# A change to a kernel

A Trainium2 kernel in Tile. Each change is traced through the code before it is run; then its result is given, and at the end why.

## The inputs

From the reference program:

~~~python
D_MODEL = 1024
BATCH = 1
SEQ = 1024
DEPTH = 1
MEM_LEN = 256
N_MLSTM_HEADS = 4
MLSTM_HEAD_DIM = 128
MLSTM_WIDTH = N_MLSTM_HEADS * MLSTM_HEAD_DIM
CONV_WIDTH = 4
MLSTM_CHUNK = 128
N_DIFF_HEADS = 4
DIFF_QK_DIM = 64
DIFF_V_DIM = 2 * DIFF_QK_DIM
DIFF_WIDTH = N_DIFF_HEADS * DIFF_V_DIM
Q_BLOCK = 128
N_MEM_HEADS = 4
MEM_HEAD_DIM = 128
MEM_WIDTH = N_MEM_HEADS * MEM_HEAD_DIM
MIX_WIDTH = MLSTM_WIDTH + DIFF_WIDTH + MEM_WIDTH
IN_WIDTHS = (MLSTM_WIDTH, MLSTM_WIDTH, MLSTM_WIDTH,
             2 * N_DIFF_HEADS * DIFF_QK_DIM, 2 * N_DIFF_HEADS * DIFF_QK_DIM, DIFF_WIDTH, DIFF_WIDTH,
             MEM_WIDTH, MEM_WIDTH)
IN_WIDTH = 4608
NORM_EPS = 1e-6
kernel_name = 'hybrid_mlstm_diffattn_memxattn'
_first_inputs = setup_inputs
_narrow_inputs = setup_inputs
~~~

The reference program's inputs, by name, type and shape:

~~~text
x: float32 [1, 1024, 1024]
mem: float32 [1, 256, 1024]
norm_g: float32 [1, 1024]
w_in: float32 [1, 1024, 4608]
conv_w: float32 [1, 4, 512]
conv_b: float32 [1, 512]
wq_m: float32 [1, 4, 128, 128]
wk_m: float32 [1, 4, 128, 128]
wv_m: float32 [1, 4, 128, 128]
w_if: float32 [1, 1536, 8]
b_if: float32 [1, 8]
mnorm_g: float32 [1, 512]
skip_m: float32 [1, 512]
lam_q1: float32 [1, 64]
lam_k1: float32 [1, 64]
lam_q2: float32 [1, 64]
lam_k2: float32 [1, 64]
dnorm_g: float32 [1, 512]
mem_norm_g: float32 [1, 1024]
w_mem_kv: float32 [1, 1024, 1024]
w_out: float32 [1, 1536, 1024]
final_g: float32 [1024]
~~~

## The kernel

This version passes the check below.

~~~python
from contextlib import ExitStack
import concourse.bass as bass
import concourse.tile as tile
from concourse import mybir
from concourse.masks import make_identity
from concourse._compat import with_exitstack
F32 = mybir.dt.float32
F32R = mybir.dt.float32r
BF16 = mybir.dt.bfloat16
AF = mybir.ActivationFunctionType
ALU = mybir.AluOpType
AX = mybir.AxisListType
P = 128
S = 1024
D = 1024
NB = 8
H = 4
EPS = 1e-6
NEG = -1.0e30
LAM_INIT = 0.2
CS = float(P) ** -0.5
POOL_LO = ("wkm0", "wkm1")
BUFS = {"h": 16, "w": 8, "g": 7, "qk": 11, "vd": 4, "p": 4, "pT": 2, "od": 2}
WIDE = ("qk", "od")
C_XM, C_OM, C_ZM, C_QD, C_KD, C_VD, C_ZD, C_QC, C_ZC = [512 * i for i in range(9)]
@with_exitstack
def hybrid_layer(ctx: ExitStack, tc: tile.TileContext, x, mem, norm_g, w_in, conv_w, conv_b, wq_m, wk_m,
                 wv_m, w_if, b_if, mnorm_g, skip_m, lam_q1, lam_k1, lam_q2, lam_k2, dnorm_g, mem_norm_g,
                 w_mem_kv, w_out, final_g, out):
    nc = tc.nc
    act, dve, pool, pe = nc.scalar, nc.vector, nc.gpsimd, nc.tensor
    load = nc.sync.dma_start
    store = nc.sync.dma_start
    x, mem, w_in, w_mem_kv, w_out, out = x[0], mem[0], w_in[0], w_mem_kv[0], w_out[0], out[0]
    cst = ctx.enter_context(tc.tile_pool(name="cst", bufs=1))
    sm = ctx.enter_context(tc.tile_pool(name="sm", bufs=3))
    ps = ctx.enter_context(tc.tile_pool(name="ps", bufs=2, space=bass.MemoryType.PSUM))
    dr = ctx.enter_context(tc.tile_pool(name="dr", bufs=1, space=bass.MemoryType.DRAM))
    big = ctx.enter_context(tc.tile_pool(name="big", bufs=1))
    def slot(tag, name, dt=F32, n=1024):
        tile_ = big.tile([P, max(n, 1032) if tag in WIDE else n], dt, tag=tag, bufs=BUFS[tag], name=name)
        return tile_[:, :n] if tag in WIDE else tile_
    def half(name):
        return slot("g", name, n=512)
    def pj(name):
        return ps.tile([P, 512], F32, tag="pj", name=name)
    def po(name):
        return ps.tile([P, 512], F32, tag="o", name=name)
    def pbig(name):
        return ps.tile([P, 1024], F32, tag="s", name=name)
    act.preload_act_table_set("natural_log_exp_and_others")
    ident = cst.tile([P, P], F32, name="ident")
    make_identity(nc, ident)
    identb = cst.tile([P, P], BF16, name="identb")
    dve.tensor_copy(out=identb, in_=ident)
    maskb = cst.tile([P, P], BF16, name="maskb")
    dve.memset(maskb, 0.0)
    pool.affine_select(out=maskb, in_=maskb, pattern=[[-1, P]], compare_op=ALU.is_ge, fill=NEG, base=0,
                       channel_multiplier=1)
    mhalf = cst.tile([P, 8], F32, name="mhalf")
    dve.memset(mhalf, -0.5)
    def rsqrt_mean(dst, ssq, n, width, tag):
        t = sm.tile([P, 8], F32, tag="rs", name=f"rs_{tag}")
        dve.tensor_scalar(out=t[:, :width], in0=ssq, scalar1=1.0 / n, scalar2=EPS, op0=ALU.mult, op1=ALU.add)
        pool.tensor_tensor(out=dst, in0=t[:, :width], in1=mhalf[:, :width], op=ALU.pow)
    def split(dst_hi, dst_lo, src):
        act.activation(dst_hi, src, AF.Copy)
        dve.tensor_tensor(out=dst_lo, in0=src, in1=dst_hi.bitcast(F32), op=ALU.subtract)
    def split_w(hi, lo, raw, lo_eng=None):
        pool.tensor_scalar(out=hi, in0=raw, scalar1=1.0, scalar2=0.0, op0=ALU.mult, op1=ALU.add)
        (lo_eng or dve).tensor_tensor(out=lo, in0=raw, in1=hi.bitcast(F32), op=ALU.subtract)
    def sigmoid(dst, src, tmp):
        act.activation(tmp, src, AF.Exp, scale=-1.0)
        act.activation(tmp, tmp, AF.Ln, bias=1.0)
        act.activation(dst, tmp, AF.Exp, scale=-1.0)
    stream, raws = [], {}
    def plan_w(src, c0, tag, wide=False, wtag="w", rtag="w"):
        v = src.rearrange("(k p) c -> p k c", p=P)
        for g in range(2 if wide else 1):
            ap = v[:, 4 * g:4 * g + 4, c0:c0 + 256] if wide else v[:, :, c0:c0 + P]
            stream.append((f"{tag}{g}" if wide else tag, ap, 4 if wide else 8, wtag, rtag))
    for h in range(H):
        plan_w(w_mem_kv, h * P, f"wkm{h}")
    for cg in range(2):
        plan_w(w_mem_kv, 512 + 256 * cg, f"wvm{cg}", True, "qk")
    for h in range(H):
        plan_w(w_in, C_QC + h * P, f"wqc{h}")
        plan_w(w_in, C_ZC + h * P, f"wzc{h}")
    for cg in range(2):
        plan_w(w_in, C_VD + 256 * cg, f"wvd{cg}", True)
    for h in range(H):
        for c0, n_, hh in ((C_QD, "wqd", h), (C_KD, "wkd", h), (C_ZD, "wzd", h - 1)):
            if hh >= 0:
                plan_w(w_in, c0 + hh * P, f"{n_}{hh}")
    plan_w(w_in, C_OM, "wom0", True)
    plan_w(w_in, C_ZD + 3 * P, "wzd3")
    for h in range(H):
        plan_w(w_in, C_XM + h * P, f"wxm{h}")
    plan_w(w_in, C_OM + 256, "wom1", True)
    for h in range(H):
        plan_w(w_in, C_ZM + h * P, f"wzm{h}", False, "w", "w" if h < 3 else "vd")
    def fetch_w(n):
        while len(raws) < min(n, len(stream)):
            tag, ap, kk, _, rtag = stream[len(raws)]
            raw = raws[tag] = slot(rtag, f"{tag}r")
            load(out=raw.rearrange("p (k c) -> p k c", k=kk), in_=ap)
    def load_w(tag):
        i = [e[0] for e in stream].index(tag)
        fetch_w(i + 1 + (tag != "wzc1"))
        kk, wtag = stream[i][2:4]
        hi, lo = [slot(wtag, f"{tag}{part}", F32R) for part in range(2)]
        split_w(hi, lo, raws[tag], pool if tag in POOL_LO else None)
        return [v.rearrange("p (k c) -> p k c", k=kk) for v in (hi, lo)]
    def load_w256(tag):
        return [load_w(f"{tag}{g}") for g in range(2)]
    def hT_ap(t, k, part, c0, n):
        return hT[t, k // 2, part][:, k % 2, c0:c0 + n]
    def proj_T(w, t, tag):
        acc = pj(tag)
        n = 0
        for k in range(8):
            for wp, hp in ((0, 0), (0, 1), (1, 0)):
                pe.matmul(acc, lhsT=w[wp][:, k, :], rhs=hT_ap(t, k, hp, 0, 512), start=n == 0, stop=n == 23)
                n += 1
        return acc
    def proj_N(w2, b, tag):
        acc = pj(tag)[:, :256]
        n = 0
        for k in range(8):
            for hp, wp in ((0, 0), (0, 1), (1, 0)):
                pe.matmul(acc, lhsT=hT_ap(b // 4, k, hp, (b % 4) * P, P), rhs=w2[k // 4][wp][:, k % 4, :],
                          start=n == 0, stop=n == 23)
                n += 1
        return acc
    Y = dr.tile([NB, P, 8, P], F32, name="Yd")
    def store_y(kt, t, ap):
        store(out=Y[4 * t:4 * t + 4, :, kt, :].rearrange("b p s -> p b s"),
              in_=ap.rearrange("p (b s) -> p b s", b=4))
    def norm_transpose(src, blocks, g_, tag, sink):
        gbc, gsrc = g_
        for b in blocks:
            xt = slot("p", f"{tag}x{b}")
            load(out=xt, in_=src[b * P:(b + 1) * P, :])
            if b == 0 and gsrc is not None:
                load(out=gbc, in_=gsrc[0].partition_broadcast(P))
            xn = slot("pT", f"{tag}n{b}")
            ssq = sm.tile([P, 1], F32, tag="ssq", name=f"{tag}ssq{b}")
            act.activation(xn, xt, AF.Square, accum_out=ssq)
            rstd = sm.tile([P, 1], F32, tag="rstd", name=f"{tag}rstd{b}")
            rsqrt_mean(rstd, ssq, D, 1, f"{tag}{b}")
            dve.scalar_tensor_tensor(out=xn, in0=xt, scalar=rstd, in1=gbc, op0=ALU.mult, op1=ALU.mult)
            pt = pbig(f"{tag}pt{b}")
            for k in range(8):
                pe.transpose(out=pt[:, k * P:(k + 1) * P], in_=xn[:, k * P:(k + 1) * P], identity=ident)
            for k0, kk, dhi, dlo in sink(b):
                split(dhi, dlo, pt[:, k0 * P:(k0 + kk) * P].rearrange("p (k t) -> p k t", k=kk))
    mT = [[slot("vd", f"mT{g}{part}", F32R).rearrange("p (k m) -> p k m", k=4) for part in range(2)]
          for g in range(2)]
    hT = {}
    for t in range(2):
        for kp in range(4):
            for part in range(2):
                hT[t, kp, part] = slot("h", f"hT{t}{kp}{part}", F32R).rearrange("p (k t) -> p k t", k=2)
    def m_sink(b):
        return [[4 * g, 4] + [mT[g][part][:, :, b * P:(b + 1) * P] for part in range(2)] for g in range(2)]
    def x_sink(b):
        c = slice((b % 4) * P, (b % 4 + 1) * P)
        return [[2 * kp, 2] + [hT[b // 4, kp, part][:, :, c] for part in range(2)] for kp in range(4)]
    mgbc = slot("qk", "mgbc")
    gbc = slot("od", "gbc")
    norm_transpose(mem, range(2), (mgbc, mem_norm_g), "m", m_sink)
    kmh = slot("qk", "kmh", F32R).rearrange("p (h m) -> p h m", h=H)
    kml = slot("qk", "kml", F32R).rearrange("p (h m) -> p h m", h=H)
    vm = slot("qk", "vm").rearrange("p (b c) -> p b c", b=2)
    def km_head(h):
        w = load_w(f"wkm{h}")
        acc = pj(f"km{h}")[:, :256]
        n = 0
        for k in range(8):
            for wp, mp_ in ((0, 0), (0, 1), (1, 0)):
                pe.matmul(acc, lhsT=w[wp][:, k, :], rhs=mT[k // 4][mp_][:, k % 4, :], start=n == 0, stop=n == 23)
                n += 1
        split(kmh[:, h, :], kml[:, h, :], acc)
    def vm_cols(cg):
        w2 = load_w256(f"wvm{cg}")
        for b in range(2):
            acc = pj(f"vm{cg}{b}")[:, :256]
            n = 0
            for k in range(8):
                for mp_, wp in ((0, 0), (0, 1), (1, 0)):
                    pe.matmul(acc, lhsT=mT[k // 4][mp_][:, k % 4, b * P:(b + 1) * P],
                              rhs=w2[k // 4][wp][:, k % 4, :], start=n == 0, stop=n == 23)
                    n += 1
            act.activation(vm[:, b, cg * 256:(cg + 1) * 256], acc, AF.Copy)
    wcomb = cst.tile([P, 64], F32, name="wcomb")
    def gate_weights():
        wif = sm.tile([P, 12, 8], F32, tag="wif", bufs=1, name="wif")
        load(out=wif, in_=w_if[0].rearrange("(g p) c -> p g c", p=P))
        wsrc, wt = slot("p", "wsrc"), slot("pT", "wt")
        pc = po("wcp")
        for g, src in enumerate((wq_m, wk_m, wv_m)):
            half_ = slice((g % 2) * 512, (g % 2) * 512 + 512)
            raw, wT = wsrc[:, half_], wt[:, half_]
            load(out=raw.rearrange("p (h e) -> p h e", h=H), in_=src[0].rearrange("h d e -> d h e"))
            pt = po(f"wtp{g}")
            for h in range(H):
                pe.transpose(out=pt[:, h * P:(h + 1) * P], in_=raw[:, h * P:(h + 1) * P], identity=ident)
            act.activation(wT, pt, AF.Copy)
            if g == 1:
                for h in range(H):
                    for i in range(2):
                        pe.matmul(pc[:, h * 8:h * 8 + 8], lhsT=wt[:, i * 512 + h * P:i * 512 + (h + 1) * P],
                                  rhs=wif[:, 4 * i + h, :], start=i == 0, stop=i == 1)
        for h in range(H):
            pe.matmul(pc[:, 32 + h * 8:40 + h * 8], lhsT=wt[:, h * P:(h + 1) * P], rhs=wif[:, 8 + h, :], start=True,
                      stop=True)
        dve.tensor_copy(out=wcomb, in_=pc[:, :64])
    qc, szc = {}, {}
    wc_ = {}
    def cross_weights(h):
        qc[h] = slot("qk", f"qch{h}", F32R), slot("qk", f"qcl{h}", F32R)
        szc[h] = slot("od", f"szc{h}", n=1032)[:, :1024]
        wc_[h] = load_w(f"wqc{h}"), load_w(f"wzc{h}")
    def cross_proj(h, t):
        (qh, ql), sz = qc[h], szc[h]
        c = slice(t * 512, t * 512 + 512)
        split(qh[:, c], ql[:, c], proj_T(wc_[h][0], t, f"qc{h}{t}"))
        acc = proj_T(wc_[h][1], t, f"zc{h}{t}")
        sigmoid(sz[:, c], acc, sz[:, c])
        dve.tensor_tensor(out=sz[:, c], in0=acc, in1=sz[:, c], op=ALU.mult)
    def cross_core(h, t):
        (qh, ql), sz = qc[h], szc[h]
        sc = pbig(f"sc{h}{t}").rearrange("p (b m) -> p b m", b=4)
        for b in range(4):
            tok = slice((4 * t + b) * P, (4 * t + b + 1) * P)
            for n, (a_, b_) in enumerate(((qh, kmh), (qh, kml), (ql, kmh))):
                pe.matmul(sc[:, b, :], lhsT=a_[:, tok], rhs=b_[:, h, :], start=n == 0, stop=n == 2)
        nb = sm.tile([P, 4], F32, tag="cnb", name=f"cnb{h}{t}")
        dve.tensor_reduce(out=nb, in_=sc, op=ALU.max, axis=AX.X)
        dve.tensor_scalar(out=nb, in0=nb, scalar1=-CS, scalar2=None, op0=ALU.mult)
        pr = slot("p", f"cp{h}{t}").rearrange("p (b m) -> p b m", b=4)
        sums = sm.tile([P, 4], F32, tag="csum", name=f"csum{h}{t}")
        for b in range(4):
            act.activation(pr[:, b, :], sc[:, b, :], AF.Exp, scale=CS, bias=nb[:, b:b + 1],
                           accum_out=sums[:, b:b + 1])
        dve.reciprocal(out=sums, in_=sums)
        for b in range(4):
            pool.tensor_scalar(out=pr[:, b, :], in0=pr[:, b, :], scalar1=sums[:, b:b + 1], scalar2=0.0,
                               op0=ALU.mult, op1=ALU.add)
        pT = [slot(t_, f"cpT{t_}{h}{t}", F32R).rearrange("p (m s) -> p m s", m=2) for t_ in ("p", "pT")]
        for m in range(2):
            pt = po(f"cpt{h}{t}{m}")
            for b in range(4):
                pe.transpose(out=pt[:, b * P:(b + 1) * P], in_=pr[:, b, m * P:(m + 1) * P], identity=ident)
            split(pT[0][:, m, :], pT[1][:, m, :], pt)
        acc = po(f"oc{h}{t}")
        for m in range(2):
            for n, (a_, b_) in enumerate(((vmh, 0), (vml, 0), (vmh, 1))):
                pe.matmul(acc, lhsT=a_[:, m, h * P:(h + 1) * P], rhs=pT[b_][:, m, :], start=m == 0 and n == 0,
                          stop=m == 1 and n == 2)
        c = slice(t * 512, t * 512 + 512)
        dve.tensor_tensor(out=sz[:, c], in0=acc, in1=sz[:, c], op=ALU.mult)
        store_y(4 + h, t, sz[:, c])
    def x_block(b):
        norm_transpose(x, (b,), (gbc, norm_g if b == 0 else None), "x", x_sink)
    km_head(0)
    km_head(1)
    x_block(0)
    km_head(2)
    x_block(1)
    km_head(3)
    x_block(2)
    vm_cols(0)
    x_block(3)
    vm_cols(1)
    cross_weights(0)
    x_block(4)
    cross_proj(0, 0)
    x_block(5)
    cross_weights(1)
    x_block(6)
    cross_proj(1, 0)
    x_block(7)
    vmh = slot("qk", "vmh", F32R).rearrange("p (b c) -> p b c", b=2)
    vml = slot("qk", "vml", F32R).rearrange("p (b c) -> p b c", b=2)
    split_w(vmh, vml, vm, pool)
    mn = cst.tile([P, H], F32, name="mn")
    sk = cst.tile([P, H], F32, name="sk")
    cb = cst.tile([P, H], F32, name="cb")
    cw = cst.tile([P, 4, H], F32, name="cw")
    bif = cst.tile([P, 8], F32, name="bif")
    load(out=mn, in_=mnorm_g[0].rearrange("(h p) -> p h", p=P))
    load(out=sk, in_=skip_m[0].rearrange("(h p) -> p h", p=P))
    load(out=cb, in_=conv_b[0].rearrange("(h p) -> p h", p=P))
    for k in range(4):
        load(out=cw[:, k, :], in_=conv_w[0][k].rearrange("(h p) -> p h", p=P))
    load(out=bif, in_=b_if[0].partition_broadcast(P))
    dnc = cst.tile([P, H], F32, name="dnc")
    load(out=dnc, in_=dnorm_g[0].rearrange("(h p) -> p h", p=P))
    dve.tensor_scalar(out=dnc, in0=dnc, scalar1=1.0 - LAM_INIT, scalar2=None, op0=ALU.mult)
    lamt = slot("p", "lamt")
    lamv = lamt[:, :256].rearrange("p (i e) -> p i e", i=4)
    for i, v in enumerate((lam_q1, lam_k1, lam_q2, lam_k2)):
        load(out=lamv[:, i, :], in_=v[0].partition_broadcast(P))
    nlam = cst.tile([P, 1], F32, name="nlam")
    lt = lamt[:, 256:384].rearrange("p (i e) -> p i e", i=2)
    ls = cst.tile([P, 2], F32, name="ls")
    for i in range(2):
        dve.tensor_tensor(out=lt[:, i, :], in0=lamv[:, 2 * i, :], in1=lamv[:, 2 * i + 1, :], op=ALU.mult)
    dve.tensor_reduce(out=ls, in_=lt, op=ALU.add, axis=AX.X)
    act.activation(ls, ls, AF.Exp)
    dve.tensor_tensor(out=nlam, in0=ls[:, 1:2], in1=ls[:, 0:1], op=ALU.subtract)
    dve.tensor_scalar(out=nlam, in0=nlam, scalar1=LAM_INIT, scalar2=None, op0=ALU.subtract)
    gate_weights()
    cross_proj(0, 1)
    cross_proj(1, 1)
    for h in range(H):
        if h > 1:
            cross_weights(h)
            for t in range(2):
                cross_proj(h, t)
        if h == H - 1:
            wvd0 = load_w256("wvd0")
        for t in range(2):
            cross_core(h, t)
    lo64, hi64 = slice(0, 64), slice(64, 128)
    QA, KA, KB, od_, ssq_, zg = {}, {}, {}, {}, {}, {}
    def diff_proj(h):
        w = load_w(f"wqd{h}")
        q = QA[h] = [slot("qk", f"QA{h}{m}", F32R) for m in range(2)]
        for t in range(2):
            c = slice(t * 512, t * 512 + 512)
            acc = proj_T(w, t, f"qd{h}{t}")
            for m, src, oth in ((0, lo64, hi64), (1, hi64, lo64)):
                act.activation(q[m][src, c], acc[src], AF.Copy)
                dve.tensor_tensor(out=q[m][oth, c], in0=acc[src], in1=q[m][src, c].bitcast(F32), op=ALU.subtract)
        w = load_w(f"wkd{h}")
        ka = KA[h] = [slot("qk", f"KA{h}{m}", F32R) for m in range(2)]
        kb = KB[h] = slot("qk", f"KB{h}", F32R)
        for t in range(2):
            c = slice(t * 512, t * 512 + 512)
            acc = proj_T(w, t, f"kd{h}{t}")
            for m, src, oth in ((0, lo64, hi64), (1, hi64, lo64)):
                for dst in (src, oth):
                    act.activation(ka[m][dst, c], acc[src], AF.Copy)
                dve.tensor_tensor(out=kb[src, c], in0=acc[src], in1=ka[m][src, c].bitcast(F32), op=ALU.subtract)
    def diff_block(h, j):
        if h not in od_:
            od_[h] = slot("od", f"od{h}", n=1032)[:, :1024].rearrange("p (b c) -> p b c", b=NB)
            ssq_[h] = sm.tile([P, NB], F32, tag="dssq", name=f"dssq{h}")
        od, ssq = od_[h], ssq_[h]
        n = (j + 1) * P
        nb = sm.tile([P, 2], F32, tag="dnb", name=f"dnb{h}{j}")
        sums = sm.tile([P, 2], F32, tag="dsum", name=f"dsum{h}{j}")
        pp = []
        for m in range(2):
            sc = pbig(f"ds{h}{j}{m}")
            lhs = QA[h][m][:, j * P:(j + 1) * P]
            hi = (lo64, hi64)[m]
            for c0 in range(0, n, 512):
                w_ = min(512, n - c0)
                last = c0 + w_ == n
                pe.matmul(sc[:, c0:c0 + w_], lhsT=lhs, rhs=KA[h][m][:, c0:c0 + w_], start=True, stop=False)
                pe.matmul(sc[:, c0:c0 + w_], lhsT=lhs[hi], rhs=KB[h][hi, c0:c0 + w_], start=False, stop=not last)
                if last:
                    pe.matmul(sc[:, n - P:n], lhsT=identb, rhs=maskb, start=False, stop=True)
            dve.tensor_reduce(out=nb[:, m:m + 1], in_=sc[:, :n], op=ALU.max, axis=AX.X)
            dve.tensor_scalar(out=nb[:, m:m + 1], in0=nb[:, m:m + 1], scalar1=-0.125, scalar2=None, op0=ALU.mult)
            p_ = slot("p", f"dp{h}{j}{m}")
            act.activation(p_[:, :n], sc[:, :n], AF.Exp, scale=0.125, bias=nb[:, m:m + 1], accum_out=sums[:, m:m + 1])
            pp.append(p_)
        dve.reciprocal(out=sums, in_=sums)
        dve.tensor_tensor(out=sums[:, 1:2], in0=sums[:, 1:2], in1=nlam, op=ALU.mult)
        pool.tensor_scalar(out=pp[1][:, :n], in0=pp[1][:, :n], scalar1=sums[:, 1:2], scalar2=0.0, op0=ALU.mult,
                           op1=ALU.add)
        dve.scalar_tensor_tensor(out=pp[0][:, :n], in0=pp[0][:, :n], scalar=sums[:, 0:1], in1=pp[1][:, :n],
                                 op0=ALU.mult, op1=ALU.add)
        pT = slot("pT", f"dpT{h}{j}")
        for g in range(0, j + 1, 4):
            cnt = min(4, j + 1 - g)
            pt = po(f"dpt{h}{j}{g}")
            for i in range(cnt):
                pe.transpose(out=pt[:, i * P:(i + 1) * P], in_=pp[0][:, (g + i) * P:(g + i + 1) * P], identity=ident)
            if g:
                dve.tensor_copy(out=pT[:, g * P:(g + cnt) * P], in_=pt[:, :cnt * P])
            else:
                act.activation(pT[:, g * P:(g + cnt) * P], pt[:, :cnt * P], AF.Copy)
        acc = po(f"dov{h}{j}")[:, :P]
        for i in range(j + 1):
            pe.matmul(acc, lhsT=pT[:, i * P:(i + 1) * P], rhs=vd[h][:, i, :], start=i == 0, stop=i == j)
        dve.tensor_copy(out=od[:, j, :], in_=acc)
        sq = sm.tile([P, P], F32, tag="dsq", name=f"dsq{h}{j}", bufs=2)
        act.activation(sq, acc, AF.Square, accum_out=ssq[:, j:j + 1])
    def diff_z(h):
        w = load_w(f"wzd{h}")
        for t in range(2):
            acc = proj_T(w, t, f"zd{h}{t}")
            sg = zg[h, t] = half(f"szd{h}{t}")
            sigmoid(sg, acc, sg)
            dve.scalar_tensor_tensor(out=sg, in0=acc, scalar=dnc[:, h:h + 1], in1=sg, op0=ALU.mult, op1=ALU.mult)
    def diff_finish(h):
        od = od_[h]
        rstd = sm.tile([P, NB], F32, tag="drstd", name=f"drstd{h}")
        rsqrt_mean(rstd, ssq_[h], P, NB, f"d{h}")
        for j in range(NB):
            pool.tensor_scalar(out=od[:, j, :], in0=od[:, j, :], scalar1=rstd[:, j:j + 1], scalar2=0.0,
                               op0=ALU.mult, op1=ALU.add)
        for t in range(2):
            sg = zg[h, t]
            pt = po(f"dot{h}{t}")
            for i in range(4):
                pe.transpose(out=pt[:, i * P:(i + 1) * P], in_=od[:, 4 * t + i, :], identity=ident)
            dve.tensor_tensor(out=sg, in0=pt, in1=sg, op=ALU.mult)
            store_y(h, t, sg)
    vd = [slot("vd", f"vd{h}").rearrange("p (b c) -> p b c", b=NB) for h in range(H)]
    def vd_cols(cg, w2=None):
        w2 = w2 or load_w256(f"wvd{cg}")
        for b in range(NB):
            acc = proj_N(w2, b, f"vd{cg}{b}")
            act.activation(vd[2 * cg][:, b, :], acc[:, :P], AF.Copy)
            dve.tensor_copy(out=vd[2 * cg + 1][:, b, :], in_=acc[:, P:])
    vd_cols(0, wvd0)
    vd_cols(1)
    diff_proj(0)
    SOd = [dr.tile([P, 512], F32, name=f"SOd{b}") for b in range(NB)]
    def om_cols(cg):
        w2 = load_w256(f"wom{cg}")
        for b in range(NB):
            acc = proj_N(w2, b, f"om{cg}{b}")
            so = half(f"so{cg}{b}")[:, :256]
            sigmoid(so, acc, so)
            store(out=SOd[b][:, cg * 256:(cg + 1) * 256], in_=so)
    for h in range(H):
        for i, j in enumerate((0, 7, 1, 6, 2, 5, 3, 4)):
            diff_block(h, j)
            if h and i == 2:
                diff_finish(h - 1)
        if h + 1 < H:
            diff_proj(h + 1)
        diff_z(h)
        if h == 2:
            om_cols(0)
    xm, xcv = [], []
    for h in range(H):
        xm.append(slot("qk" if h < 3 else "vd", f"xm{h}"))
        xcv.append(slot("qk" if h < 3 else "vd", f"xcv{h}"))
    wkm, wvm, wqs = slot("qk", "wkm"), slot("qk", "wvm"), slot("qk", "wqs")
    wkc = wkm[:, :544].rearrange("p (h e) -> p h e", h=H)
    wvc = wvm[:, :544].rearrange("p (h e) -> p h e", h=H)
    wq = wqs[:, :512].rearrange("p (h e) -> p h e", h=H)
    SG = wqs[:, 512:].rearrange("p (b k c) -> p b k c", b=NB, k=8)
    def mlstm_weights():
        load(out=wq, in_=wq_m[0].rearrange("h d e -> d h e"))
        load(out=wkc[:, :, :P], in_=wk_m[0].rearrange("h d e -> d h e"))
        load(out=wvc[:, :, :P], in_=wv_m[0].rearrange("h d e -> d h e"))
        for i, dst in enumerate((wkc, wvc)):
            pool.tensor_scalar(out=dst[:, :, P:], in0=wcomb[:, 32 * i:32 * i + 32].rearrange("p (h c) -> p h c", h=H),
                               scalar1=1.0, scalar2=0.0, op0=ALU.mult, op1=ALU.add)
    QKd = dr.tile([NB, P, 2, H, P], F32, name="QKd")
    SKd = dr.tile([NB, P, H, P], F32, name="SKd")
    KVd = dr.tile([NB, P, 1024], F32, name="KVd")
    SZd = [dr.tile([4, P, 512], F32, name=f"SZd{t}") for t in range(2)]
    def xm_proj(h):
        w = load_w(f"wxm{h}")
        for t in range(2):
            act.activation(xm[h][:, t * 512:(t + 1) * 512], proj_T(w, t, f"xm{h}{t}"), AF.Copy)
        xc = xcv[h]
        act.activation(xc, xm[h], AF.Identity, scale=cw[:, 3, h:h + 1], bias=cb[:, h:h + 1])
        for k in range(3):
            d = 3 - k
            dve.scalar_tensor_tensor(out=xc[:, d:], in0=xm[h][:, :S - d], scalar=cw[:, k, h:h + 1], in1=xc[:, d:],
                                     op0=ALU.mult, op1=ALU.add)
        sg = slot("p", f"xsg{h}")
        sigmoid(sg, xc, sg)
        dve.tensor_tensor(out=xc, in0=xc, in1=sg, op=ALU.mult)
    def qk_head(h):
        xh, xl = slot("qk", f"xh{h}", F32R), slot("qk", f"xl{h}", F32R)
        split(xh, xl, xcv[h])
        for t in range(2):
            c = slice(t * 512, t * 512 + 512)
            tmp = slot("pT" if t else "qk", f"qkt{h}{t}")[:, :1024]
            for i in range(2):
                acc = po(f"qk{h}{t}{i}")
                for n, (a_, b_) in enumerate(((0, xh), (0, xl), (1, xh))):
                    pe.matmul(acc, lhsT=wqk[a_][:, i, h, :], rhs=b_[:, c], start=n == 0, stop=n == 2)
                act.activation(tmp[:, i * 512:(i + 1) * 512], acc, AF.Copy, scale=1.0 if i else CS)
            for i in range(2):
                store(out=QKd[4 * t:4 * t + 4, :, i, h, :].rearrange("b p s -> p b s"),
                      in_=tmp[:, i * 512:(i + 1) * 512].rearrange("p (b s) -> p b s", b=4))
        tmp = slot("od", f"skx{h}", n=1032)[:, :1024]
        pool.tensor_scalar(out=tmp, in0=xcv[h], scalar1=sk[:, h:h + 1], scalar2=0.0, op0=ALU.mult, op1=ALU.add)
        store(out=SKd[:, :, h, :].rearrange("b p s -> p b s"), in_=tmp.rearrange("p (b s) -> p b s", b=NB))
    def kv_block(b):
        tok = slice(b * P, (b + 1) * P)
        kv = slot("od", f"kv{b}")
        v4 = kv[:, 512:].rearrange("p (g h c) -> p g h c", g=2, h=2)
        sgv = SG[:, b].rearrange("p (s g h) c -> p s g h c", s=2, g=2)
        pk = [po(f"ka{b}{g}")[:, :272].rearrange("p (h c) -> p h c", h=2) for g in range(2)]
        pv = pbig(f"vb{b}")
        for h in range(H):
            pe.matmul(pk[h // 2][:, h % 2, :], lhsT=xcv[h][:, tok], rhs=wkc[:, h, :], start=True, stop=True)
        for h in range(H):
            o = (h // 2) * 512 + (h % 2) * 136
            pe.matmul(pv[:, o:o + 136], lhsT=xm[h][:, tok], rhs=wvc[:, h, :], start=True, stop=True)
        vb = pv.rearrange("p (g r) -> p g r", g=2)[:, :, :272].rearrange("p g (h c) -> p g h c", h=2)
        for g in range(2):
            act.activation(kv[:, g * 256:(g + 1) * 256].rearrange("p (h c) -> p h c", h=2), pk[g][:, :, :P], AF.Copy)
            dve.tensor_copy(out=sgv[:, 0, g], in_=pk[g][:, :, P:])
        dve.tensor_copy(out=v4, in_=vb[:, :, :, :P])
        dve.tensor_copy(out=sgv[:, 1], in_=vb[:, :, :, P:])
        store(out=KVd[b], in_=kv)
    RBd = dr.tile([2, H, S], F32, name="RBd")
    DCd = dr.tile([H, NB], F32, name="DCd")
    dec = cst.tile([P, H, NB], F32, name="dec")
    colA = cst.tile([P, NB, H], F32, name="colA")
    colW = cst.tile([P, NB, H], F32, name="colW")
    colE = cst.tile([P, NB, H], F32, name="colE")
    def gates():
        G = cst.tile([P, NB, 8], F32, name="G")
        dve.tensor_reduce(out=G, in_=SG.rearrange("p b k c -> p b c k"), op=ALU.add, axis=AX.X)
        dve.tensor_tensor(out=G, in0=G, in1=bif.unsqueeze(1).broadcast_to([P, NB, 8]), op=ALU.add)
        LF = cst.tile([P, NB, H], F32, name="LF")
        L2 = cst.tile([P, NB, H], F32, name="L2")
        act.activation(L2, G[:, :, 4:], AF.Abs)
        act.activation(L2, L2, AF.Exp, scale=-1.0)
        act.activation(L2, L2, AF.Ln, bias=1.0)
        dve.tensor_scalar(out=LF, in0=G[:, :, 4:], scalar1=0.0, scalar2=None, op0=ALU.min)
        dve.tensor_tensor(out=LF, in0=LF, in1=L2, op=ALU.subtract)
        pf, pi = pbig("pf"), pbig("pi")
        for b in range(NB):
            pe.transpose(out=pf[0:H, b * P:(b + 1) * P], in_=LF[:, b, :], identity=ident)
        for b in range(NB):
            pe.transpose(out=pi[0:H, b * P:(b + 1) * P], in_=G[:, b, 0:H], identity=ident)
        rb, rA = slot("vd", "rb"), slot("vd", "rA")
        rM, rd = slot("p", "rM"), slot("p", "rd")
        rneg, rint = slot("p", "rneg"), slot("p", "rint")
        cs_ = slot("pT", "cs")
        rows = lambda a: a[0:H]
        chk = lambda a: a[0:H].rearrange("p (b s) -> p b s", b=NB)
        pool.memset(rows(rd), 1.0)
        pool.memset(chk(rd)[:, :, 0:1], 0.0)
        pool.memset(cs_[0:96], 0.0)
        pool.memset(rows(rneg), 0.0)
        dve.tensor_tensor_scan(out=rows(rb), data0=rows(rd), data1=pf[0:H], initial=0.0, op0=ALU.mult, op1=ALU.add)
        dve.tensor_tensor(out=rows(rA), in0=pi[0:H], in1=rows(rb), op=ALU.subtract)
        act.activation(chk(rneg)[:, 1:, 0], chk(rb)[:, :NB - 1, P - 1], AF.Copy)
        dve.tensor_tensor_scan(out=rows(rM), data0=rows(rneg), data1=rows(rA), initial=0.0, op0=ALU.add, op1=ALU.max)
        mp = cst.tile([H, NB], F32, name="mp")
        pool.memset(mp, 0.0)
        dve.tensor_tensor(out=mp[:, 1:], in0=chk(rb)[:, :NB - 1, P - 1], in1=chk(rM)[:, :NB - 1, P - 1], op=ALU.add)
        dve.tensor_tensor(out=chk(rint), in0=mp.unsqueeze(2).broadcast_to([H, NB, P]), in1=chk(rM), op=ALU.subtract)
        act.activation(rows(rint), rows(rint), AF.Exp)
        act.activation(rows(rd), rows(rM), AF.Copy, scale=-1.0)
        store(out=RBd[0], in_=rows(rd))
        store(out=RBd[1], in_=rows(rint))
        decr = cst.tile([H, NB], F32, name="decr")
        dve.tensor_copy(out=decr, in_=chk(rint)[:, :, P - 1])
        store(out=DCd, in_=decr)
        load(out=dec, in_=DCd.partition_broadcast(P))
        act.activation(cs_[0:H], rows(rA), AF.Copy)
        dve.tensor_tensor(out=cs_[32:32 + H].rearrange("p (b s) -> p b s", b=NB), in0=chk(rA),
                          in1=chk(rM)[:, :, P - 1:P].broadcast_to([H, NB, P]), op=ALU.subtract)
        dve.tensor_tensor(out=cs_[64:64 + H], in0=rows(rb), in1=rows(rM), op=ALU.add)
        pcol = pbig("pcol")
        for b in range(NB):
            pe.transpose(out=pcol[:, b * P:b * P + 96], in_=cs_[0:96, b * P:(b + 1) * P], identity=ident[0:96, 0:96])
        pcv = pcol.rearrange("p (b s) -> p b s", b=NB)
        dve.tensor_copy(out=colA, in_=pcv[:, :, 0:H])
        act.activation(colW, pcv[:, :, 32:32 + H], AF.Exp)
        act.activation(colE, pcv[:, :, 64:64 + H], AF.Exp, scale=-1.0)
    wqk = []
    def split_wqk():
        wqk.extend(slot("qk", f"wqk{part}", F32R).rearrange("p (i h e) -> p i h e", i=2, h=H) for part in range(2))
        for i, src in enumerate((wq, wkc[:, :, :P])):
            split_w(wqk[0][:, i], wqk[1][:, i], src)
    mlstm_weights()
    for h in range(H):
        xm_proj(h)
    diff_finish(H - 1)
    for b in range(NB):
        kv_block(b)
    split_wqk()
    qk_head(0)
    gates()
    for h in range(1, H):
        qk_head(h)
    om_cols(1)
    wzm = [load_w(f"wzm{h}") for h in range(H)]
    def zm_half(t):
        for h in range(H):
            acc = proj_T(wzm[h], t, f"zm{h}{t}")
            sg = half(f"szm{h}{t}")
            sigmoid(sg, acc, sg)
            dve.tensor_tensor(out=sg, in0=acc, in1=sg, op=ALU.mult)
            store(out=SZd[t][:, :, h * P:(h + 1) * P].rearrange("b p s -> p b s"),
                  in_=sg.rearrange("p (b s) -> p b s", b=4))
    fg = slot("p", "fg")
    load(out=fg, in_=final_g.partition_broadcast(P))
    hs = lambda a, h, o=0, n=P, st=P: a[:, o + h * st:o + h * st + n]
    ymr_ = {}
    ct_ = {-1: None}
    uu, sk_, soz_ = {}, {}, {}
    def chunk(c):
        tok = slice(c * P, (c + 1) * P)
        kv = slot("qk", f"kvc{c}", n=1032)
        v1 = kv[:, 512:].rearrange("p (h s) -> p h s", h=H)
        load(out=kv[:, :512], in_=KVd[c, :, :512])
        load(out=v1[:, :, :P], in_=KVd[c, :, 512:].rearrange("p (h s) -> p h s", h=H))
        pool.memset(v1[:, :, P:], 1.0)
        t1 = slot("qk", f"t1{c}")
        load(out=t1, in_=QKd[c].rearrange("p g h s -> p (g h s)"))
        rbc = slot("qk", f"rbc{c}")
        for g in range(2):
            load(out=rbc[:, g * 512:(g + 1) * 512].rearrange("p (h s) -> p h s", h=H),
                 in_=RBd[g, :, tok].partition_broadcast(P))
        wc_ = slot("od", f"wc{c}", n=1032)
        t2 = t3 = rbc
        pS = po(f"pS{c}")
        for h in range(H):
            pe.matmul(hs(pS, h), lhsT=hs(t1, h, 512), rhs=hs(t1, h), start=True, stop=True)
        for h in range(H):
            dve.tensor_scalar(out=hs(t3, h), in0=hs(rbc, h), scalar1=colA[:, c, h:h + 1], scalar2=None, op0=ALU.add)
        pool.affine_select(out=t3[:, :512].rearrange("p (h s) -> p h s", h=H),
                           in_=t3[:, :512].rearrange("p (h s) -> p h s", h=H), pattern=[[0, H], [1, P]],
                           compare_op=ALU.is_ge, fill=NEG, base=0, channel_multiplier=-1)
        act.activation(t3[:, :512], t3[:, :512], AF.Exp)
        dve.tensor_tensor(out=t2[:, :512], in0=pS, in1=t3[:, :512], op=ALU.mult)
        dve.tensor_tensor(out=t2[:, 512:], in0=t1[:, :512], in1=t2[:, 512:], op=ALU.mult)
        wav = wc_[:, :516].rearrange("p (h s) -> p h s", h=H)
        for h in range(H):
            pool.tensor_scalar(out=wav[:, h, :], in0=hs(kv, h, 512, 129, 130), scalar1=colW[:, c, h:h + 1],
                               scalar2=0.0, op0=ALU.mult, op1=ALU.add)
        ct = ct_[c - 1]
        two = lambda a: [a[:, g * 512:g * 512 + 260].rearrange("p (h s) -> p h s", h=2) for g in range(2)]
        pn = two(pbig(f"pn{c}"))
        for h in range(H):
            o = pn[h // 2][:, h % 2, :129]
            if c:
                pe.matmul(o, lhsT=hs(t2, h, 512), rhs=ct[:, h, :], start=True, stop=False)
            pe.matmul(o, lhsT=hs(t2, h), rhs=hs(kv, h, 512, 129, 130), start=c == 0, stop=True)
        if c < NB - 1:
            pu = two(pbig(f"pu{c}"))
            for h in range(H):
                pe.matmul(pu[h // 2][:, h % 2, :129], lhsT=hs(kv, h), rhs=wav[:, h, :], start=True, stop=True)
            cn = ct_[c] = wc_[:, 516:].rearrange("p (h s) -> p h s", h=H)
            if c == 0:
                for g in range(2):
                    dve.tensor_copy(out=cn[:, 2 * g:2 * g + 2, :], in_=pu[g][:, :, :129])
            else:
                for h in range(H):
                    dve.scalar_tensor_tensor(out=cn[:, h, :], in0=ct[:, h, :], scalar=dec[:, h, c:c + 1],
                                             in1=pu[h // 2][:, h % 2, :129], op0=ALU.mult, op1=ALU.add)
        r = sm.tile([P, 2, 2], F32, tag="mr", name=f"mr{c}")
        for g in range(2):
            act.activation(r[:, g], pn[g][:, :, 128], AF.Abs)
        r4 = r.rearrange("p g h -> p (g h)")
        dve.tensor_tensor(out=r4, in0=r4, in1=colE[:, c, :], op=ALU.max)
        dve.reciprocal(out=r4, in_=r4)
        uu[c] = t1
        u = t1[:, :512]
        for h in range(H):
            act.activation(hs(u, h), pn[h // 2][:, h % 2, :P], AF.Copy, scale=r4[:, h:h + 1])
    def chunk_out(c):
        u, ym = uu[c][:, :512], uu[c][:, 512:]
        soz = slot("qk", f"soz{c}")
        load(out=soz[:, :512], in_=SOd[c])
        load(out=soz[:, 512:], in_=SZd[c // 4][c % 4])
        skx = half(f"skc{c}")
        load(out=skx, in_=SKd[c].rearrange("p h s -> p (h s)"))
        dve.tensor_tensor(out=u, in0=u, in1=soz[:, :512], op=ALU.mult)
        mv = sm.tile([P, H, 2], F32, tag="mv", name=f"mv{c}")
        for h in range(H):
            st = sm.tile([P, 6], F32, tag="bst", name=f"bst{c}{h}")
            dve.bn_stats(out=st, in_=hs(u, h))
            dve.bn_aggr(out=mv[:, h, :], in_=st)
        rst = sm.tile([P, H], F32, tag="mrs", name=f"mrs{c}")
        dve.tensor_scalar(out=rst, in0=mv[:, :, 1], scalar1=EPS, scalar2=None, op0=ALU.add)
        pool.tensor_tensor(out=rst, in0=rst, in1=mhalf[:, :H], op=ALU.pow)
        for h in range(H):
            dve.tensor_scalar(out=hs(u, h), in0=hs(u, h), scalar1=mv[:, h, 0:1], scalar2=rst[:, h:h + 1], op0=ALU.subtract,
                              op1=ALU.mult)
        pt = po(f"mt{c}")
        for h in range(H):
            pe.transpose(out=hs(pt, h), in_=hs(u, h), identity=ident)
        for h in range(H):
            dve.scalar_tensor_tensor(out=hs(ym, h), in0=hs(pt, h), scalar=mn[:, h:h + 1], in1=hs(skx, h),
                                     op0=ALU.mult, op1=ALU.add)
        dve.tensor_tensor(out=ym, in0=ym, in1=soz[:, 512:], op=ALU.mult)
        ymr = ymr_[c] = slot("pT", f"ymr{c}", F32R)
        split(ymr[:, :512], ymr[:, 512:], ym)
    wo = {}
    KORD = (2, 3, 4, 5, 0, 1)
    def load_wo(kps):
        wov = w_out.rearrange("(k p) c -> p k c", p=P)
        for kp in kps:
            for nh in range(2):
                raw = slot("p", f"wor{kp}{nh}")
                load(out=raw.rearrange("p (k c) -> p k c", k=2),
                     in_=wov[:, 2 * kp:2 * kp + 2, nh * 512:(nh + 1) * 512])
                for part in range(2):
                    wo[kp, nh, part] = slot("w" if kp > 3 else "h", f"wo{kp}{nh}{part}", F32R)
                hi, lo = wo[kp, nh, 0], wo[kp, nh, 1]
                act.activation(hi, raw, AF.Copy)
                (pool if nh else dve).tensor_tensor(out=lo, in0=raw, in1=hi.bitcast(F32), op=ALU.subtract)
    yp_ = {}
    def out_prefetch(c):
        yr = slot("p", f"yr{c}")
        load(out=yr, in_=Y[c].rearrange("p k s -> p (k s)"))
        yh, yl = yp_[c] = slot("vd", f"yh{c}", F32R), slot("vd", f"yl{c}", F32R)
        split(yh, yl, yr)
    def out_block(c):
        (yh, yl), ymr = yp_[c], ymr_[c]
        xr = slot("qk", f"xr{c}")
        load(out=xr, in_=x[c * P:(c + 1) * P, :])
        fs = sm.tile([P, 2], F32, tag="fssq", name=f"fssq{c}")
        accs = [pj(f"op{c}{nh}") for nh in range(2)]
        def products(nh, kps, c0=0, n_=512):
            for kp in kps:
                for k in (2 * kp, 2 * kp + 1):
                    yp = [hs(ymr, k), hs(ymr, k, 512)] if k < 4 else [hs(yh, k - 4), hs(yl, k - 4)]
                    o = (k % 2) * 512 + c0
                    for n, (a_, b_) in enumerate(((0, 0), (0, 1), (1, 0))):
                        pe.matmul(accs[nh][:, c0:c0 + n_], lhsT=yp[a_], rhs=wo[kp, nh, b_][:, o:o + n_],
                                  start=k == 2 * KORD[0] and n == 0, stop=k == 2 * KORD[-1] + 1 and n == 2)
        fr = sm.tile([P, 1], F32, tag="rstd", name=f"frstd{c}")
        if c == NB - 1:
            xg = slot("qk", f"xg{c}")
            fs3 = sm.tile([P, 4], F32, tag="fssq3", name="fssq3", bufs=1)
            accs.append(po("op72"))
            for i, (nh, c0, n_) in enumerate(((0, 0, 512), (1, 0, 256), (1, 256, 256))):
                if i == 2:
                    accs[1] = accs[2]
                products(nh, KORD, c0, n_)
                acc = accs[nh][:, c0:c0 + n_]
                cs = slice(nh * 512 + c0, nh * 512 + c0 + n_)
                dve.tensor_tensor(out=xr[:, cs], in0=acc, in1=xr[:, cs], op=ALU.add)
                act.activation(acc, xr[:, cs], AF.Square, accum_out=fs3[:, i:i + 1])
                dve.tensor_tensor(out=xg[:, cs], in0=xr[:, cs], in1=fg[:, cs], op=ALU.mult)
            dve.tensor_reduce(out=fr, in_=fs3[:, :3], op=ALU.add, axis=AX.X)
            rsqrt_mean(fr, fr, D, 1, f"f{c}")
            act.activation(xr[:, :512], xg[:, :512], AF.Copy, scale=fr)
            store(out=out[c * P:(c + 1) * P, :512], in_=xr[:, :512])
            dve.tensor_scalar(out=xr[:, 512:], in0=xg[:, 512:], scalar1=fr, scalar2=None, op0=ALU.mult)
            nc.scalar.dma_start(out=out[c * P:(c + 1) * P, 512:], in_=xr[:, 512:])
            return
        for kps, nhs in (((KORD[:4], (0, 1)), (KORD[4:], (0, 1))) if c == 0 else ((KORD, (0,)), (KORD, (1,)))):
            for nh in nhs:
                products(nh, kps)
        for nh in range(2):
            acc = accs[nh]
            cs = slice(nh * 512, (nh + 1) * 512)
            dve.tensor_tensor(out=xr[:, cs], in0=acc, in1=xr[:, cs], op=ALU.add)
            act.activation(acc, xr[:, cs], AF.Square, accum_out=fs[:, nh:nh + 1])
        dve.tensor_tensor(out=fr, in0=fs[:, 0:1], in1=fs[:, 1:2], op=ALU.add)
        rsqrt_mean(fr, fr, D, 1, f"f{c}")
        for nh in range(2):
            cs = slice(nh * 512, (nh + 1) * 512)
            dve.scalar_tensor_tensor(out=xr[:, cs], in0=xr[:, cs], scalar=fr, in1=fg[:, cs], op0=ALU.mult, op1=ALU.mult)
            store(out=out[c * P:(c + 1) * P, cs], in_=xr[:, cs])
    chunk(0)
    chunk(1)
    zm_half(0)
    chunk_out(0)
    load_wo(KORD[:2])
    zm_half(1)
    load_wo(KORD[2:3])
    out_prefetch(0)
    load_wo(KORD[3:5])
    chunk(2)
    load_wo(KORD[5:])
    chunk_out(1)
    out_prefetch(1)
    for c in range(NB):
        if 0 < c and c + 2 < NB:
            chunk(c + 2)
        if 0 < c < NB - 1:
            chunk_out(c + 1)
        if 1 < c + 1 < NB:
            out_prefetch(c + 1)
        out_block(c)
_INS = ['x', 'mem', 'norm_g', 'w_in', 'conv_w', 'conv_b', 'wq_m', 'wk_m', 'wv_m', 'w_if', 'b_if', 'mnorm_g', 'skip_m',
        'lam_q1', 'lam_k1', 'lam_q2', 'lam_k2', 'dnorm_g', 'mem_norm_g', 'w_mem_kv', 'w_out', 'final_g']
_OUTS = [((1, 1024, 1024), 'float32')]
def kernel(**inputs):
    import numpy as _np
    import concourse.bacc as _bacc
    import concourse.tile as _tile
    from concourse import mybir as _mybir
    from concourse.bass_utils import run_bass_kernel_spmd as _run
    nc = _bacc.Bacc("TRN2", target_bir_lowering=False, num_devices=1)
    arrays, args = {}, []
    for name in _INS:
        a = _np.ascontiguousarray(inputs[name])
        arrays[f"in_{name}_dram"] = a
        args.append(nc.dram_tensor(f"in_{name}_dram", a.shape, _mybir.dt.from_np(a.dtype), kind="ExternalInput").ap())
    for i, (shape, dtype) in enumerate(_OUTS):
        dt = _mybir.dt.from_np(_np.dtype(dtype))
        args.append(nc.dram_tensor(f"out_{i}_dram", shape, dt, kind="ExternalOutput").ap())
    with _tile.TileContext(nc, schedule_with_timeline_sim=True) as tc:
        hybrid_layer(tc, *args)
    r = _run(nc, [arrays], core_ids=[0])
    got = tuple(r.results[0][f"out_{i}_dram"] for i in range(len(_OUTS)))
    return got[0]
~~~

## The check

Each version is built for the chip and then run in the instruction-level simulator with its race detector on. The run must end, and the outputs must be finite and agree with the reference within bounds. A version can fail by a data race, a semaphore race, a deadlock, NaN or inf, wrong values, a read of memory that it has not written, or a refusal by the build. The simulator fills memory that was never written with NaN and refuses most reads of bytes that still belong to an earlier tile. Tile gives a tile its slot at its first write; tiles of one tag take their slots in the order in which the code first writes them, while other ready work may be reordered; a deadlock over slots is found when the kernel is built. The race detector takes semaphore waits and drains, with what follows from them, as order. Queue order serves between TensorE's matmuls and transposes, except in the row-tile case below; on another engine it does not order a compute instruction's write after an earlier compute instruction's read, whatever the distance. It also counts as data races, when nothing orders them, two engines on one PSUM bank and 32-partition quadrant, reads included; two matmuls from different row tiles of one tiling mode into one bank and quadrant; and two Pool instructions in which different Q7 cores both read or both write the same 16 partitions, the cores being counted from each operand's start partition. A wait on an engine's compute instruction covers its earlier compute instructions. Most reads of SBUF or PSUM bytes last written under another tensor's name are refused, padding included.

## Change 1, to the kernel above

~~~diff
--- before.py
+++ after.py
@@ -20,7 +20,7 @@
 LAM_INIT = 0.2
 CS = float(P) ** -0.5
 POOL_LO = ("wkm0", "wkm1")
-BUFS = {"h": 16, "w": 8, "g": 7, "qk": 11, "vd": 4, "p": 4, "pT": 2, "od": 2}
+BUFS = {"h": 16, "w": 7, "g": 7, "qk": 12, "vd": 4, "p": 4, "pT": 2, "od": 2}
 WIDE = ("qk", "od")
 C_XM, C_OM, C_ZM, C_QD, C_KD, C_VD, C_ZD, C_QC, C_ZC = [512 * i for i in range(9)]
 @with_exitstack
@@ -108,7 +108,7 @@
         i = [e[0] for e in stream].index(tag)
         fetch_w(i + 1 + (tag != "wzc1"))
         kk, wtag = stream[i][2:4]
-        hi, lo = [slot(wtag, f"{tag}{part}", F32R) for part in range(2)]
+        hi, lo = [slot("qk" if part and tag in ("wzc1", "wzm3") else wtag, f"{tag}{part}", F32R) for part in range(2)]
         split_w(hi, lo, raws[tag], pool if tag in POOL_LO else None)
         return [v.rearrange("p (k c) -> p k c", k=kk) for v in (hi, lo)]
     def load_w256(tag):
@@ -336,14 +336,16 @@
                 dve.tensor_tensor(out=q[m][oth, c], in0=acc[src], in1=q[m][src, c].bitcast(F32), op=ALU.subtract)
         w = load_w(f"wkd{h}")
         ka = KA[h] = [slot("qk", f"KA{h}{m}", F32R) for m in range(2)]
-        kb = KB[h] = slot("qk", f"KB{h}", F32R)
+        kb = KB[h] = [slot("qk", f"KB{h}{m}", F32R) for m in range(2)]
         for t in range(2):
             c = slice(t * 512, t * 512 + 512)
             acc = proj_T(w, t, f"kd{h}{t}")
             for m, src, oth in ((0, lo64, hi64), (1, hi64, lo64)):
                 for dst in (src, oth):
                     act.activation(ka[m][dst, c], acc[src], AF.Copy)
-                dve.tensor_tensor(out=kb[src, c], in0=acc[src], in1=ka[m][src, c].bitcast(F32), op=ALU.subtract)
+                for dst in (src, oth):
+                    dve.tensor_tensor(out=kb[m][dst, c], in0=acc[src], in1=ka[m][src, c].bitcast(F32),
+                                      op=ALU.subtract)
     def diff_block(h, j):
         if h not in od_:
             od_[h] = slot("od", f"od{h}", n=1032)[:, :1024].rearrange("p (b c) -> p b c", b=NB)
@@ -356,12 +358,11 @@
         for m in range(2):
             sc = pbig(f"ds{h}{j}{m}")
             lhs = QA[h][m][:, j * P:(j + 1) * P]
-            hi = (lo64, hi64)[m]
             for c0 in range(0, n, 512):
                 w_ = min(512, n - c0)
                 last = c0 + w_ == n
                 pe.matmul(sc[:, c0:c0 + w_], lhsT=lhs, rhs=KA[h][m][:, c0:c0 + w_], start=True, stop=False)
-                pe.matmul(sc[:, c0:c0 + w_], lhsT=lhs[hi], rhs=KB[h][hi, c0:c0 + w_], start=False, stop=not last)
+                pe.matmul(sc[:, c0:c0 + w_], lhsT=lhs, rhs=KB[h][m][:, c0:c0 + w_], start=False, stop=not last)
                 if last:
                     pe.matmul(sc[:, n - P:n], lhsT=identb, rhs=maskb, start=False, stop=True)
             dve.tensor_reduce(out=nb[:, m:m + 1], in_=sc[:, :n], op=ALU.max, axis=AX.X)
@@ -698,7 +699,8 @@
                 load(out=raw.rearrange("p (k c) -> p k c", k=2),
                      in_=wov[:, 2 * kp:2 * kp + 2, nh * 512:(nh + 1) * 512])
                 for part in range(2):
-                    wo[kp, nh, part] = slot("w" if kp > 3 else "h", f"wo{kp}{nh}{part}", F32R)
+                    tag = "qk" if (kp, nh, part) == (5, 1, 1) else "w" if kp > 3 else "h"
+                    wo[kp, nh, part] = slot(tag, f"wo{kp}{nh}{part}", F32R)
                 hi, lo = wo[kp, nh, 0], wo[kp, nh, 1]
                 act.activation(hi, raw, AF.Copy)
                 (pool if nh else dve).tensor_tensor(out=lo, in0=raw, in1=hi.bitcast(F32), op=ALU.subtract)
~~~

### Trace

1. Hunks in diff order.
- `BUFS`: "w" goes from 8 to 7 slots of 4096 bytes, "qk" from 11 to 12 slots of 4128 bytes.
- `load_w`: the lo parts of "wzc1" and "wzm3" take tag "qk". Raws, hi parts and all other lo parts keep their tags.
- `diff_proj`: `KB[h]` becomes two "qk" tiles, each written on both 64-partition halves.
- `diff_block`: the second score matmul contracts over 128 partitions with `KB[h][m]` instead of over 64; `hi` goes.
- `load_wo`: tile (5, 1, 1) takes "qk" instead of "w".

2. Space. Does the extra 32 bytes fit?
- `big`: h 65536 + w 28672 + g 14336 + qk 49536 + vd 16384 + p 16384 + pT 8192 + od 8256 = 207296.
- `cst`, with 32-byte padding: ident 512, identb 256, maskb 256, mhalf 32, wcomb 256, mn/sk/cb 96, cw 64, bif/dnc/nlam/ls 128, dec and the three col tiles 512, G 256, LF and L2 256, mp and decr 64, giving 2688.
- `sm`: fourteen 32-byte tags with 3 buffers 1344, wif 384, dsq 1024, fssq3 32, giving 2784.
- Total 212768. The Trainium skill's SBUF page gives about 208 KiB usable. The sum is close under it. The earlier version left 32 bytes more. It fits on this sum.

3. Tag "w" in the first loads. `load_w("wkm0")` writes wkm0r, wkm1r, then hi and lo: 4. `load_w("wkm1")` adds wkm2r, hi, lo: 7. `load_w("wkm2")` first writes wkm3r, the eighth. wkm0r is free once the wkm0 split is done, and the wkm0 parts are free after `km_head(0)`'s matmuls. Nothing later in the code is needed, so this advances. The wvm parts are "qk" tiles and only their raws sit in "w"; these are freed by their splits.

4. Tag "w" at the cross weights. `cross_weights(0)` loads wqc0 and wzc0. `wc_[0]` is read by `cross_proj(0, 0)` and again by `cross_proj(0, 1)`, which comes after `gate_weights()`. So wqc0 hi/lo and wzc0 hi/lo, 4 slots, stay held until then. During `load_w("wzc0")`, `fetch_w(i + 1 + (tag != "wzc1"))` already writes wqc1r: 5 held once wzc0r is released.

5. `cross_weights(1)` calls `load_w("wqc1")`. The condition is true, so `fetch_w(i + 2)` writes wzc1r: 6. Then `split_w` writes wqc1 hi: 7. Then wqc1 lo, whose tag is still "w" because only "wzc1" and "wzm3" are named: the eighth tile. Seven slots exist. Which of the seven can be released?
- wqc1r: read by the very instruction that writes wqc1 lo, so it is held.
- wqc1 hi: that instruction also reads it (`in1=hi.bitcast(F32)`), and `cross_proj(1, ...)` needs it.
- wzc1r: released only after wzc1 hi and lo are written. wzc1 hi is a "w" tile, written after wqc1 lo in code order.
- wqc0 and wzc0 parts: released after the projections qc01 and zc01.

6. Could qc01 run early, as ready work? Its accumulator is `pj(tag)`, tag "pj", 2 slots. The code order of "pj" here is qc00, zc00, qc10, zc10, qc01, zc01. qc10 can take its bank, since its first matmul reads `w[0]`, the hi part. zc10's first write reads wzc1 hi. qc01 may be first written only after zc10. So qc01 waits on zc10's first write, that waits on wzc1 hi, that follows wqc1 lo in tag "w", and wqc1 lo waits on a slot that qc01 or zc01 must free. The cycle closes.

7. Does this count disagree with the passing constant 8? With 8, wqc1 lo takes the eighth slot and wqc1r is then released, leaving 7. wzc1 hi takes the eighth, and wzc1 lo would be a ninth. There zc10's first two matmuls use only `w[0]`, so zc10 takes a bank, qc01 takes the other bank, runs to its end and frees wqc0 for wzc1 lo. That escape needs wzc1 hi to be placed first. With 7 slots the block comes one or two tiles sooner, at wqc1 lo, before zc10 can start, so the escape is gone. Even past wqc1 lo, the six parts plus wzc1r would fill all 7 slots and wzc1 hi would be the eighth. Moving wzc1 lo to "qk" frees nothing at either point.

8. wzm loads. wzm0 and wzm1 parts are 4, wzm2r 5, wzm2 hi/lo 7; wzm3r is in "vd". wzm2r is released, wzm3 hi takes its slot, and wzm3 lo goes to "qk". At most 7 are held, so this place fits by itself.

9. "wo" tiles. KORD ends in kps 0 and 1; kp 4 and kp 5 take "w" for 4 + 3 tiles, 7 in all, and the eighth is (5, 1, 1) in "qk". The count matches the new constant once the zm halves release their weights. For the rest of the run it would take one of the 12 "qk" slots.

10. "qk" in the diff phase. Per head there are QA 2, KA 2, KB 2 = 6. `diff_proj(h + 1)` is issued after all of head h's blocks, so two heads make 12 at most, which equals the new constant. In the cross phase kmh, kml, vm, vmh, vml, four q tiles and wzc1 lo make 10.

11. New KB writes. `kb[m][dst, c]` has `in0=acc[src]` in PSUM and `in1=ka[m][src, c]` in SBUF: one PSUM tensor input, as the Trainium skill's PSUM page requires, and only one SBUF tensor input, so no pair of SBUF inputs starts in different quadrants. Both halves of both tiles are written for t = 0 and 1 before any matmul reads them.

12. Score arithmetic. `QA[h][m]` holds the rounded q on one half and its residual on the other. `KB[h][m]` carries the k residual on both halves, so the new product adds q_hi·k_lo + q_lo·k_lo, a better approximation of q·k. The two matmuls of a group now both use all 128 rows. No wrong value arises.

13. Weighing. The diff-attention rewrite, the wzm part, the wo part and the space sum close. The fault is steps 5 to 7: eight "w" tiles are needed at wqc1 lo with seven slots, and every holder depends on work behind that write through the "pj" order. It holds on every schedule that keeps the stated tag order, and slot deadlocks are found at build. The forecast is a deadlock reported while the kernel is built.

Verdict before the run: it deadlocks (chance of passing: 5 in 100).

### Result

The version deadlocked.

~~~text
DeadlockException: Deadlock detected!
Tile wqc11_660 (needed by I-662, InstTensorTensor from kernel.py::71) is waiting for a slot of tag 'w' of pool 'big' (bufs=7); all of that tag's slots are held by wqc00_534, wqc01_535, wqc10_659, wqc1r_538, wzc00_540, wzc01_541, wzc1r_657.
If the tiles on a line above must be live at the same time, raise bufs= for their tag or give some of them another tag.
  line 801, in kernel: with _tile.TileContext(nc, schedule_with_timeline_sim=True) as tc:
~~~

## Trying a fix

Trace steps 5 and 6 found this fault: wqc11_660 is the lo part of "wqc1", and the seven holders under bufs=7 are the six tiles of step 5 plus wzc1r_657. The repair must take wqc1 lo out of "w", because "qk" has slots to spare there.

~~~diff
--- before.py
+++ after.py
@@ -109,5 +109,6 @@
         fetch_w(i + 1 + (tag != "wzc1"))
         kk, wtag = stream[i][2:4]
-        hi, lo = [slot("qk" if part and tag in ("wzc1", "wzm3") else wtag, f"{tag}{part}", F32R) for part in range(2)]
+        hi, lo = [slot("qk" if part and tag in ("wqc1", "wzc1", "wzm3") else wtag, f"{tag}{part}", F32R)
+                  for part in range(2)]
         split_w(hi, lo, raws[tag], pool if tag in POOL_LO else None)
         return [v.rearrange("p (k c) -> p k c", k=kk) for v in (hi, lo)]
~~~

With wqc1 lo in "qk", wqc1 hi is the seventh "w" tile; wqc1r is then released and wzc1 hi takes its slot. In code order "qk" reaches 11 of 12: kmh, kml, vm, four q tiles, two lo parts, vmh, vml. Later "w" peaks stay at seven. The space total remains 212768. The remaining risk is a fault in the rewritten scores that the deadlock hid, which the recount makes small. Chance of passing: 89 in 100.

The patched version passed the check.

The patched version passed, so the slot cycle is gone; it was not run on a chip. The patch cures the fault: it keeps every hunk and moves one more tile, at the price of one "qk" slot that was spare there. The single run tests the hunks together and proves none of them alone. "the six tiles of step 5 plus wzc1r_657" is inexact: step 5 itself lists wzc1r among the seven. The word "must" is too strong: by the same count, moving the lo part of "wqc0" or "wzc0" to "qk" instead would also leave seven "w" tiles at wqc1 lo, though that was not run.

## Why change 1 failed

The rule that decides the case, from the check's text, is that tiles of one tag are first written in code order. An unplaced lo part therefore also holds back the hi tile behind it. Before the change, the eighth "w" slot kept that hi tile reachable, so the projections that free the older weights could run.

On a chip. The build stops while the instructions are being ordered, so no program exists and nothing reaches a chip.

The trace in hindsight. The trace's forecast was right, and steps 5 and 6 decided it.

Step 7 says the block comes "one or two tiles sooner". It is two: with 8 slots the first tile without a place was wzc1 lo, and wqc1 lo and wzc1 hi come before it.

Step 13 says "every holder depends on work behind that write through the "pj" order". The four wqc0 and wzc0 parts do. wqc1r and wqc1 hi are held by the blocked subtract itself, and wzc1r by the order of tag "w".

The patched version's pass agrees with steps 2 and 8 to 12, since it keeps those hunks, though no run tested one of them alone.

To carry over. When a tag loses a slot and single tiles are moved to another tag to pay for it, recount the live tiles at every first write of that tag, prefetched raws included. Where they exceed the slots, check that at least one holder's last reader can run without the blocked write.
